# A change to a kernel

A Trainium2 kernel in raw Bass for eight cores. Each change is traced through the code before it is run; then its result is given, and at the end why.

## The inputs

From the reference program:

~~~python
D_MODEL = 4096
BATCH = 2
SEQ = 4096
DEPTH = 1
CHUNK = 64
Q_BLOCK = 128
D_MIX = D_MODEL
D_CONV = D_MIX // 2
CONV_WIDTH = 3
N_HEADS = 16
V_HEAD_DIM = 128
D_ATTN = N_HEADS * V_HEAD_DIM
QK_NOPE_DIM = 128
ROPE_DIM = 64
QK_HEAD_DIM = QK_NOPE_DIM + ROPE_DIM
Q_LORA = 1024
KV_LORA = 512
ROPE_THETA = 10000.0
NORM_EPS = 1e-6
ATTN_SCALE = QK_HEAD_DIM ** -0.5
PROJ_SIZES = (D_CONV, D_CONV, D_CONV, D_CONV, Q_LORA, KV_LORA, ROPE_DIM, D_ATTN)
D_IN_PROJ = sum(PROJ_SIZES)
PROJ_SPLITS = tuple(int(v) for v in np.cumsum(PROJ_SIZES)[:-1])
kernel_name = "hymba_shortconv_mla_hybrid_block"
def setup_inputs(seed: int = 0) -> dict:
    key = jax.random.key(seed)
    ks = jax.random.split(key, 12)
    nrm = jax.random.normal
    return {
        "x": nrm(ks[0], (BATCH, SEQ, D_MODEL), jnp.float32),
        "g_in": 1.0 + 0.02 * nrm(ks[1], (DEPTH, D_MODEL), jnp.float32),
        "w_in": nrm(ks[2], (DEPTH, D_MODEL, D_IN_PROJ), jnp.float32) * D_MODEL ** -0.5,
        "conv_w": nrm(ks[3], (DEPTH, CONV_WIDTH, D_CONV), jnp.float32) * CONV_WIDTH ** -0.5,
        "q_norm_g": 1.0 + 0.02 * nrm(ks[4], (DEPTH, Q_LORA), jnp.float32),
        "w_uq": nrm(ks[5], (DEPTH, Q_LORA, N_HEADS * QK_HEAD_DIM), jnp.float32) * Q_LORA ** -0.5,
        "kv_norm_g": 1.0 + 0.02 * nrm(ks[6], (DEPTH, KV_LORA), jnp.float32),
        "w_ukv": nrm(ks[7], (DEPTH, KV_LORA, N_HEADS * (QK_NOPE_DIM + V_HEAD_DIM)), jnp.float32) * KV_LORA ** -0.5,
        "w_out": nrm(ks[8], (DEPTH, D_MIX, D_MODEL), jnp.float32) * D_MIX ** -0.5,
        "g_final": 1.0 + 0.02 * nrm(ks[9], (D_MODEL,), jnp.float32),
    }
~~~

## The kernel

This version passes the check below. Parts that the changes do not touch are left out, as marked.

~~~python
import contextlib
import numpy as np
import concourse.bass as bass
import concourse.mybir as mybir
from concourse.bass_utils import run_bass_kernel_spmd
F32 = mybir.dt.float32
F32R = mybir.dt.float32r
BF16 = mybir.dt.bfloat16
AF = mybir.ActivationFunctionType
ALU = mybir.AluOpType
AX = mybir.AxisListType
NCORES = 8
D = 4096
S = 4096
EPS = 1e-6
ATTN_SCALE = 192 ** -0.5
KB = 1024
SB0 = 16640
Z_END = 207 * KB + 512
# ... lines 20 to 26 left out
PLAN = (
# ... lines 28 to 37 left out
PASSES = ((0, 4), (4, 8), (8, 16), (16, 24), (24, 32))
NP = len(PASSES)
X_AT = {at: (4 + 2 * i, 6 + 2 * i)
        for i, at in enumerate((5, 8, 14, 16, 18, 20, 28, 30, 32, 34, 40, 42, 44, 46))}
KG_OF_B = (4, 5, 6, 7, 0, 1, 2, 3)
# ... lines 43 to 46 left out
        self.step = step
        self.n = 0
        self.at = {}
# ... lines 50 to 55 left out
    def of(self, *name):
        return self.sem, self.at[name] if Count.final else self.at.get(name, 0)
    def now(self):
        return self.sem, self.n
# ... lines 60 to 62 left out
        self.seen = {}
    def wait_ge(self, sem, value):
        if value > self.seen.get(id(sem), 0):
            self.seen[id(sem)] = value
            self.e.wait_ge(sem, value)
# ... lines 68 to 77 left out
    def take(self, n):
        for s in self.spans:
            if s[0] + n <= s[1]:
                at = s[0]
                s[0] = (at + n + 63) // 64 * 64
                return at
        assert False, (n, self.spans)
# ... lines 85 to 101 left out
        self.stack = stack
        self.tiles = {}
        self.psum = stack.enter_context(nc.psum_tensor("ps", [128, 8, 512], F32))
# ... lines 105 to 108 left out
class Core:
    def __init__(self, sh, place):
        self.sh, self.place, self.d, self.psum = sh, place, sh.d, sh.psum
        self.nc = sh.nc
        self.tag = "_" + "abcd"[place]
        self.s0, self.n, self.blocks = PLAN[place]
# ... lines 115 to 120 left out
        s0, n, blocks = self.s0, self.n, self.blocks
        self.e0 = s0 + n
        self.eP = (self.e0 + 127) // 128 * 128
        self.eT = self.eP // 128
        self.n2 = n + 32
        self.nB = blocks[-1]
        self.nA = n - self.nB
        self.NG = len(blocks)
# ... lines 129 to 132 left out
        self.GRP = [(a, a + w) for a, w in zip(starts, blocks)]
# ... lines 134 to 143 left out
    def sb(self, name, off, shape, dt=F32, end=Z_END):
        nb_ = int(np.prod(shape)) * (2 if dt == BF16 else 4)
        assert off % 32 == 0 and off + nb_ <= end, (name, off, nb_, end)
        t = self.nc.alloc_sbuf_tensor_at(name + self.tag, [128] + list(shape), dt, offset=SB0 + off)
        self.at[name] = off
        return t
    def common(self, name, off, shape, dt=F32):
        if name not in self.sh.tiles:
            self.sh.tiles[name] = self.nc.alloc_sbuf_tensor_at(name, [128] + list(shape), dt, offset=SB0 + off)
        self.at[name] = off
        return self.sh.tiles[name]
    def zsb(self, zone, name, shape, dt=F32):
        return self.sb(name, zone.take(int(np.prod(shape)) * (2 if dt == BF16 else 4)), shape, dt)
    def place_tiles(self):
        n, n2, eP, eT, nA, nB = self.n, self.n2, self.eP, self.eT, self.nA, self.nB
        sb, zsb, common = self.sb, self.zsb, self.common
        self.at = {}
        Z_RB = 128 + 64 * n2
        Z_R = Z_RB + 8 * n2
        Z_K = Z_R + 28 * KB
        Z_P = Z_K + 3840
        Z_C = Z_END - 10 * eP
# ... lines 166 to 184 left out
        self.CKVN = sb("CKVN", Z_C, [4, eP], BF16)
        self.K2 = sb("K2", Z_C + 8 * eP, [eP], BF16)
# ... lines 187 to 198 left out
        self.acc = zsb(pz, "acc", [n])
        self.idst = zsb(pz, "idst", [128])
        self.sq0 = [sb("sq0_%d" % i, Z_RB + 4 * n * i, [2, n], BF16, Z_R) for i in range(2)]
        self.units = [(j, k0, k1) for k0, k1 in PASSES for j in range(2 * NF)]
# ... lines 203 to 231 left out
        self.CQG = sb("CQG", Z_P + 32 * n, [8, n], BF16)
        z3 = Zone((Z_P + 48 * n, Z_C))
        self.CSQ = zsb(z3, "CSQ", [2, n])
# ... lines 235 to 237 left out
        self.RQB = sb("RQB", Z_RB + 4 * n2, [n])
        az = Zone((Z_R + 4 * KB, Z_R + 16 * KB), (0, Z_RB + 4 * n2), *z3_after)
        self.VH = [zsb(az, "VH%d" % i, [eT, 256], BF16) for i in range(2)]
        self.KC = [zsb(az, "KC%d" % i, [2, 512], BF16) for i in range(self.NKC)]
        self.ACC = zsb(az, "ACC", [2, 512])
        self.ls = zsb(az, "ls", [2, 512], F32R)
# ... lines 244 to 255 stand in the diff
        self.WE = 2 if nA > 640 else 3
        wo_at = [Z_P + 32 * n + 4 * KB * i for i in range(self.WE)] + [Z_R + 4 * KB * i for i in (0, 4, 5, 6, 1, 2, 3)]
        self.WO = [sb("WO%d" % i, o, [2048], BF16) for i, o in enumerate(wo_at)]
# ... lines 259 to 262 left out
        if ya < Z_RB:
            rest = [(0, ya), (ya_end, Z_R), (wo_end, Z_END)]
        elif ya < Z_C:
            rest = [(0, Z_R), (wo_end, ya), (ya_end, Z_END)]
        else:
            rest = [(0, Z_R), (wo_end, Z_C), (ya_end, Z_END)]
# ... lines 269 to 297 left out
        def one(name, step=1):
# ... lines 299 to 304 left out
        self.T = one("products_done")
        self.V = one("vector_done")
        self.A = one("scalar_done")
        self.P = one("pool_done")
# ... lines 309 to 320 left out
        self.wq_in = ring("wq_in", 2)
        self.wkv_in = ring("wkv_in", 2)
# ... lines 323 to 332 left out
    def cut(self, b_, g):
        return self.psum[:, b_, 0:self.blocks[g]]
# ... lines 335 to 338 left out
        c0, c1 = self.cols(g)
# ... lines 340 to 355 left out
        for p, (k0, k1) in enumerate(PASSES):
# ... lines 357 to 373 left out
    def xtile(self, T):
        kind, tok, wd, col = self.ltiles[T]
        return self.XG[:, :, col:col + wd] if kind == "own" else self.xb[T % NXB][:, :, :]
    def lat_banks(self, T):
        return T % 4, 6 + T % 2
    def plan_attention(self):
        s0, GRP, blocks, NG = self.s0, self.GRP, self.blocks, self.NG
# ... lines 381 to 390 stand in the diff
        at = [next(i for i, x in enumerate(per) if x[0] == g) for g in range(NG)]
# ... lines 392 to 446 stand in the diff
    def r_before(self, p, g):
        us = [u for u in self.first_units + self.unit_order if u[0] == "r"]
        i = us.index(("r", p, g))
        return us[i - 1][1:] if i else None
    def last_of(self, kinds, p):
        return [u for u in self.first_units + self.unit_order if u[0] in kinds and u[1] == p][-1]
    def chunk(self, p, c):
        return self.KC[(p * ((self.eT + 3) // 4) + c) % self.NKC]
    def chunk_freed(self, p, c):
        n_ = p * ((self.eT + 3) // 4) + c - self.NKC
# ... lines 457 to 476 stand in the diff
    def abank(self, r, d, g):
        return (6 + self.GA * (2 * r + d) + g) % 8
    def bbank(self, ct, t_):
        return (6, 7, 0, 1)[t_] if ct % 2 == 0 else 2 + t_
    def last_x(self, p, g):
        return self.last_step[p * self.NG + g]
def pe_program(C, pe):
    held = {}
    def take(b, *frees):
        for count, name in held.get(b, ()):
            pe.wait_ge(*count.of(*name))
        held[b] = frees
# ... lines 489 to 495 left out
def pe_mm(pe, o, l, r, start, stop):
    return pe.e.matmul(o, l, r, start=start, stop=stop, skip_group_check=True)
def pe_opening(C, pe, take):
    T, V, A, NG, J = C.T, C.V, C.A, C.NG, C.J
    pe.wait_ge(*V.of("ones"))
    for _ in range(WARM[C.place]):
        pe_mm(pe, C.psum[:, 7, 0:128], C.ones16[:, :], C.ones16[:, :], True, True)
    C.nb = 0
    def product(p, j, g, b_, kc):
        k0, k1 = PASSES[p]
# ... lines 506 to 514 left out
    for p, (k0, k1) in enumerate(PASSES):
        k2 = k1 - (1 if p == 0 else 2)
        for kc in range(k0, k2):
# ... lines 518 to 547 left out
    T, V, NG = C.T, C.V, C.NG
    w = C.WS[i % 2]
    for g in range(NG):
        b_ = C.nb % 8
        C.nb += 1
        take(b_, (V, ("ev", i, g)))
        c0, c1 = C.cols(g, halo)
        for kc in range(32):
# ... lines 556 to 572 left out
    T, V = C.T, C.V
# ... lines 574 to 581 left out
        kind, tok, wd, col = C.ltiles[t]
# ... lines 583 to 586 left out
        for kc in range(32):
# ... lines 588 to 607 left out
    T, V = C.T, C.V
    kind, tok, wd, col = C.ltiles[t]
    pt = C.psum[:, b_, :].bitcast(BF16)
# ... lines 611 to 616 left out
def pe_queries(C, pe, take):
    T, V, A, NG, NM = C.T, C.V, C.A, C.NG, C.NM
    pend = []
    C.nb = 0
# ... lines 621 to 625 left out
    for i in range(24):
        m = i if i < 8 else i - 8
        w = C.WS[(64 + i) % 2]
        for g in range(NG):
# ... lines 630 to 649 left out
            if i < 8:
                pend.append((m, g, C.sq2[(m * NG + g) % 3][:, 0:b - a]))
            if i == 9 and g == 0:
                while pend:
# ... lines 654 to 780 stand in the diff
    i = 4 * r + kg // 2
    bk = C.abank(r, d, g)
    if kg == 0:
        take(bk, (V, ("ha", 2 * r + d)))
    pe.wait_ge(*C.wo_in[i % C.NW].of(i))
    for kcc in range(4):
        kc = 4 * kg + kcc
        if kc < 16:
            pe.wait_ge(*C.ya_in.of("all"))
        else:
            pe.wait_ge(*C.finished(kc, g))
        src = C.YA[:, kc, a:b] if kc < 16 else C.G[:, kc - 16, a:b]
        c = 256 * (kc % 8) + 128 * d
        m = pe_mm(pe, C.psum[:, bk, 0:b - a], C.WO[i % C.NW][:, c:c + 128], src, kc == 0, kc == 31)
    if g == C.GA - 1 and (kg == 7 or (d == 1 and kg % 2)):
        m.then_inc(*T(("oa", 2 * r + d) if kg == 7 else None, ("wo", i) if d == 1 else None))
def pe_out_a(C, pe, take):
    for r in range(16):
# ... lines 799 to 807 stand in the diff
        i = 64 + 8 * ct + kg
        k4 = KG_OF_B[kg]
# ... lines 810 to 813 left out
        t0, t1 = t_ * 128, (t_ + 1) * 128
# ... lines 815 to 831 left out
        for kg in range(8):
# ... lines 833 to 852 left out
    T, V, A = C.T, C.V, C.A
    made = 0
# ... lines 855 to 902 left out
    T, V, A = C.T, C.V, C.A
# ... lines 904 to 924 left out
    T, V, A = C.T, C.V, C.A
    act.wait_ge(*V.of("yc", 15))
    for t in range(C.NT):
        kind, tok, wd, col = C.ltiles[t]
# ... lines 929 to 950 left out
def act_queries(C, act):
    T, V, A, NG = C.T, C.V, C.A, C.NG
    act.wait_ge(*T.of("tr", C.NT - 1))
    for m in range(8):
        for g in range(NG):
# ... lines 956 to 960 left out
            act.e.activation(out=C.sq2[n % 3][:, 0:b - a], in_=C.cut(n % C.NM, g), func=AF.Square, scale=1.0).then_inc(*A(("sq2", m, g)))
    for m in range(16):
        for g in range(NG):
            a, b = C.GRP[g]
            if m == 1 and g == 0:
                act.wait_ge(*V.of("rq"))
                act.e.activation(out=C.RQB[:, :], in_=C.RQB[:, :], func=AF.Sqrt, scale=1.0 / 1024, bias=C.EPSA).then_inc(*A("rqs"))
            act.wait_ge(*V.of("qe", 8 + m, g))
# ... lines 969 to 1014 stand in the diff
            act.wait_ge(*T.of("pv", x - 1))
# ... lines 1016 to 1024 stand in the diff
        act.wait_ge(*V.of("ha", dt))
        if dt > 1:
            act.wait_ge(*V.of("aca", dt - 1))
        act.e.activation(out=(C.sqA if dt else C.acA)[:, :], in_=C.HA[dt][:, :], func=AF.Square, scale=1.0).then_inc(*A(("sqa", dt)))
    act.wait_ge(*T.of("nrm_a", C.GA - 1))
    for g in range(C.GA):
        a, b = C.GRP[g]
        act.e.activation(out=C.acA[:, a:b], in_=C.psum[:, 2 + g, 0:b - a], func=AF.Sqrt, scale=1.0 / D, bias=C.EPSA).then_inc(*A(("ra", g)))
    for ct in range(8):
        for t_ in range(TB):
# ... lines 1035 to 1059 left out
def dve_tt(dve, o, a, b, op):
    return dve.e.tensor_tensor(out=o, in0=a, in1=b, op=op)
# ... lines 1062 to 1076 left out
    T, V, A, NG = C.T, C.V, C.A, C.NG
# ... lines 1078 to 1094 left out
                    dve.e.tensor_copy(out=C.acc[:, :], in_=s0_[:, 0, :]).then_inc(*V(("add", c, 2)))
# ... lines 1096 to 1131 left out
                dve.e.tensor_copy(out=hi, in_=C.acc[:, :]).then_inc(*V("hi"))
# ... lines 1133 to 1152 left out
    T, V, A, NG, n2 = C.T, C.V, C.A, C.NG, C.n2
# ... lines 1154 to 1177 left out
        for g, o, c0, c1 in products(iC, True):
# ... lines 1179 to 1195 left out
        for g, o, c0, c1 in products(ih, True):
# ... lines 1197 to 1208 left out
    T, V, A = C.T, C.V, C.A
# ... lines 1210 to 1216 left out
        kind, tok, wd, col = C.ltiles[t]
# ... lines 1218 to 1231 left out
        st, cs, t1, t2, k_ = C.stat[t % 8], C.cst[t % 3], C.t1s[t % 2], C.t2s[t % 2], C.kr[t % 2]
# ... lines 1233 to 1265 left out
    kind, tok, wd, col = C.ltiles[t]
    pt = C.psum[:, b_, :].bitcast(BF16)
# ... lines 1268 to 1270 left out
def dve_queries(C, dve):
    T, V, A, NG, NM = C.T, C.V, C.A, C.NG, C.NM
# ... lines 1273 to 1286 left out
    for m in range(16):
        for g in range(NG):
            a, b = C.GRP[g]
            if m == 1 and g == 0:
# ... lines 1291 to 1297 left out
                q_ = n // 4
# ... lines 1299 to 1302 left out
                dve.wait_ge(*V.now())
                dve.wait_ge(*C.csq_in.of("all"))
                dve_tt(dve, C.CSQ[:, :, :], C.CSQ[:, :, :], C.RQB[:, :].unsqueeze(1).to_broadcast([128, 2, n]), ALU.mult).then_inc(*V("csq"))
            k = m * NG + g
            dve.wait_ge(*T.of("pj", 72 + m, g))
            if k >= 2:
                dve.wait_ge(*A.of("gate", *divmod(k - 2, NG)))
            dve_tt(dve, C.zt[(8 * NG + k) % 2][:, 0:b - a], C.cut(nb % NM, g), C.RB[:, 32 + a:32 + b], ALU.mult).then_inc(*V(("qe", 8 + m, g)))
# ... lines 1311 to 1352 stand in the diff
    dve.wait_ge(*V.now())
    dve.wait_ge(*A.of("gate", 15, C.NG - 1))
    dve.e.tensor_copy(out=C.onesr[:, :], in_=C.ones16[:, :]).then_inc(*V())
# ... lines 1356 to 1370 stand in the diff
    gate = C.G[:, 2 * p:2 * p + 2, a:b]
    dve.wait_ge(*A.of("inv", gb))
    dve_tt(dve, C.rl[:, :, 0:b - a], C.rl[:, :, 0:b - a], gate, ALU.mult).then_inc(*V(("rg", gb)))
    dve.wait_ge(*V.of("rg", gb))
    dve.wait_ge(*T.of("pv", C.NS - 1))
    dve_tt(dve, gate, C.psum[:, 4:6, 0:b - a], C.rl[:, :, 0:b - a], ALU.mult).then_inc(*V(("fin", gb)))
def dve_out_a(C, dve):
    T, V, A, GA, nA = C.T, C.V, C.A, C.GA, C.nA
# ... lines 1379 to 1398 left out
def dve_out_b(C, dve):
    T, V, A, TB, nA = C.T, C.V, C.A, C.TB, C.nA
# ... lines 1401 to 1443 left out
        for kg in range(8):
# ... lines 1445 to 1454 left out
        for t_ in range(TB):
# ... lines 1456 to 1458 left out
def pool_program(C, pool):
    T, V, A = C.T, C.V, C.A
    def load(o, i_):
        return pool.e.dma_start(out=o, in_=i_, max_dma_last_dim=8192)
# ... lines 1463 to 1468 left out
    for u in range(len(C.units)):
        if u in X_AT:
            k0, k1 = X_AT[u]
# ... lines 1472 to 1483 left out
    if C.NT > C.nown:
# ... lines 1485 to 1488 left out
            load_other(t)
        for t in range(C.nown, C.NT - NXB):
            pool.wait_ge(*T.of("lat", t))
# ... lines 1492 to 1498 stand in the diff
    def wcast(i):
        if i < 64:
            if i >= NWC:
                pool.wait_ge(*C.wbf_in[i % NWC].of(i - NWC))
            load(C.d["wbf"][i // 8, i % 8], C.d["w_out_t"][i // 8, i % 8]).then_inc(*C.wbf_in[i % NWC](i))
    pool.wait_ge(*V.of("ws", 351))
    load_wq(0, 0)
    load_wq(1, 0)
    load_wkv(0)
    pool.wait_ge(*T.of("pj", 86, C.NG - 1))
# ... lines 1509 to 1521 stand in the diff
        if kind in "kv" and u == C.last_of("kv", p):
            pool.wait_ge(*T.of(*u))
            load_wkv(p + 2)
    def finish(gb):
        p, g = divmod(gb, C.NG)
        a, b = C.GRP[g]
        gate = C.G[:, 2 * p:2 * p + 2, a:b]
        pool.wait_ge(*A.of("inv", gb))
        pool.e.tensor_tensor(out=C.rl[:, :, 0:b - a], in0=C.rl[:, :, 0:b - a], in1=gate, op=ALU.mult).then_inc(*C.P(("rg", gb)))
        pool.wait_ge(*C.P.of("rg", gb))
        pool.wait_ge(*A.of("oc", gb))
        pool.e.tensor_tensor(out=gate, in0=C.OC[gb % C.NOC][:, :, 0:b - a], in1=C.rl[:, :, 0:b - a], op=ALU.mult).then_inc(*C.P(("fin", gb)))
    for u in C.first_units:
        after(u)
    for x in range(C.NS):
# ... lines 1537 to 1547 stand in the diff
def sp_early(C, sp):
    sp.e.dma_start(out=C.g_in[:, :], in_=C.d["g_in_t"]).then_inc(*C.g_in_in("all"))
    for u in range(EARLY):
        sp_unit(C, sp, u)
def sp_unit(C, sp, u):
    j, k0, k1 = C.units[u]
    sp.e.dma_start(out=C.ust[u % C.NU][:, 0:k1 - k0, :],
                   in_=C.d["w_in_t"][j, :, k0 * 128:k1 * 128].rearrange("p (k t) -> p k t", k=k1 - k0)).then_inc(*C.ust_in[u % C.NU](u))
# ... lines 1556 to 1566 left out
    sp.e.dma_start(out=C.stg[q % 3][:, :, :], in_=C.d["w_in_t"][i, :, c * 1024:(c + 1) * 1024].rearrange("p (k t) -> p k t", k=8)).then_inc(*C.stg_in[q % 3](q))
# ... lines 1568 to 1571 left out
def sp_program(C, sp):
    T, V, A, TB, NW, nA, n = C.T, C.V, C.A, C.TB, C.NW, C.nA, C.n
# ... lines 1574 to 1618 left out
        sp.e.dma_start(out=d["ysp"][f, :, 0:n], in_=C.YC[f % 2][:, :]).then_inc(*C.ysp_out[f % 2](f))
# ... lines 1620 to 1663 left out
    for f in range(16):
        sp.e.dma_start(out=C.YA[:, f, :], in_=d["ysp"][f, :, 0:nA]).then_inc(*C.ya_in("all"))
    sp.wait_ge(*T.of(*C.last_made))
# ... lines 1667 to 1673 stand in the diff
    load_ra(0)
    load_ra(1)
    for r in range(16):
        for kg in range(1, 8, 2):
# ... lines 1678 to 1682 left out
        sp.e.dma_start(out=C.YB[:, f, :], in_=d["ysp"][f, :, nA:n]).then_inc(*C.yb_in("all"))
# ... lines 1684 to 1694 left out
        for kg in range(8):
# ... lines 1696 to 1712 left out
        for t_ in range(TB):
# ... lines 1714 to 1719 left out
BEFORE = {"act": act_early, "dve": dve_early, "pool": pool_early, "sp": sp_early}
# ... lines 1721 to 1728 left out
def emit(sh, cores, place_d, block):
    def run_all(ename, program, eng):
        early = BEFORE.get(ename)
# ... lines 1732 to 1736 left out
        only = [eng.engine]
# ... lines 1738 to 1751 left out
    def _(e):
        run_all("pe", pe_program, e)
    @block.scalar
    def _(e):
        run_all("act", act_program, e)
    @block.vector
    def _(e):
        run_all("dve", dve_program, e)
    @block.gpsimd
    def _(e):
        run_all("pool", pool_program, e)
    @block.sync
    def _(e):
        run_all("sp", sp_program, e)
def build_program():
    nc = bass.Bass("TRN2", target_bir_lowering=False)
    stack = contextlib.ExitStack()
    with stack:
        sh = Shared(nc, stack)
        def din(name, shape):
            sh.d[name] = nc.dram_tensor(name, list(shape), F32, kind="ExternalInput").ap()
        din("x_own", [128, 32 * NMAX])
        din("x_tile", [XTMAX, 128, 4096])
        din("x_halo", [128, 64])
        din("xres", [NBMAX // 128, 8, 128, 512])
        din("cs_key", [32, 128, 128])
# ... lines 1778 to 1784 stand in the diff
        din("g_q_t", [128, 8])
        din("g_kv_b", [128, 512])
# ... lines 1787 to 1796 left out
        cores = [Core(sh, k) for k in range(4)]
        for C in cores:
# ... lines 1799 to 1802 left out
def _tile_w(w, cols, kc):
    sub = w[:, cols]
    return np.ascontiguousarray(sub.reshape(kc, 128, len(cols)).transpose(1, 0, 2)).reshape(128, -1)
def _prep_weights(g_in, w_in, conv_w, q_norm_g, w_uq, kv_norm_g, w_ukv, w_out, g_final):
    w_in = w_in[0]
    ar = np.arange
# ... lines 1809 to 1817 left out
    w_in_t = np.empty((NT_IN, 128, 4096), np.float32)
    for i, cols in enumerate(tiles):
# ... lines 1820 to 1831 stand in the diff
        cols = np.concatenate([h0 * 256 + ar(128), h1 * 256 + ar(128), h0 * 256 + 128 + ar(128), h1 * 256 + 128 + ar(128)])
        w_ukv_t[pr] = _tile_w(w_ukv[0], cols, 4)
# ... lines 1834 to 1849 left out
def kernel(x, g_in, w_in, conv_w, q_norm_g, w_uq, kv_norm_g, w_ukv, w_out, g_final):
    x = np.asarray(x, np.float32)
    wts = _prep_weights(*(np.asarray(a, np.float32) for a in
# ... lines 1853 to 1859 stand in the diff
        s0, n, blocks = PLAN[k]
        nB = blocks[-1]
        nA = n - nB
# ... lines 1863 to 1887 left out
    for c in range(8):
        b, k = divmod(c, 4)
        s0, n, blocks = PLAN[k]
        nB = blocks[-1]
        nA = n - nB
# ... lines 1893 to 1896 left out
~~~

## The check

Each version is built for the chip and then run in the instruction-level simulator with its race detector on. The run must end, and the outputs must be finite and agree with the reference within bounds. A version can fail by a data race, a semaphore race, a deadlock, NaN or inf, wrong values, a read of memory that it has not written, or a refusal by the build. The simulator fills memory that was never written with NaN and refuses most reads of bytes that still belong to an earlier tile.

## Change 1, to the kernel above

~~~diff
--- before.py
+++ after.py
@@ -244,12 +244,13 @@
         self.rl = zsb(az, "rl", [2, 512])
         self.NOC = 2 if self.s0 == 0 else 1
         self.OC = [zsb(az, "OC%d" % i, [2, 512]) for i in range(self.NOC)]
+        self.raw = zsb(az, "raw", [512])
         self.qt = zsb(az, "qt", [2, 512])
         self.QN = [zsb(az, "QN%d" % i, [2, n], BF16) for i in range(2)]
         self.QR = [zsb(az, "QR%d" % i, [n], BF16) for i in range(2)]
         self.PT = [zsb(az, "PT%d" % i, [2, 512], BF16) for i in range(4)]
         self.onesr = zsb(az, "onesr", [128], F32R)
-        self.WQ = [sb("WQ%d" % i, Z_R + (16 + 8 * i) * KB, [8, 256], BF16) for i in range(2)]
+        self.WQ = [sb("WQ%d" % i, Z_R + (16 + 8 * i) * KB, [8, 256 - 128 * i], BF16) for i in range(2)]
         self.WKV = [sb("WKV%d" % i, Z_R + (20 - 20 * i) * KB, [4, 512], BF16) for i in range(2)]
         oz = Zone(*([t for t in az.left() if t[0] < Z_R or t[0] >= Z_K] + [(Z_C, Z_C + 8 * eP)]))
         self.YA = zsb(oz, "YA", [16, nA], BF16)
@@ -381,10 +382,13 @@
         per = []
         for g, (a, b) in enumerate(GRP):
             last_t = (s0 + b + 127) // 128
-            for j in range(last_t):
-                off = max(0, 128 * j - (s0 + a))
-                m1 = min(max(0, 128 * j + 64 - (s0 + a)), b - a)
-                per.append((g, j, off, m1, j == 0, j == last_t - 1))
+            for j0 in range(0, last_t, 2):
+                ti = []
+                for j in range(j0, min(j0 + 2, last_t)):
+                    off = max(0, 128 * j - (s0 + a))
+                    m1 = min(max(0, 128 * j + 64 - (s0 + a)), b - a)
+                    ti.append((j, off, m1))
+                per.append((g, ti, j0 == 0, j0 + 2 >= last_t))
         self.per = per
         SP_ = self.SP_ = len(per)
         self.NS = NS = 8 * SP_
@@ -392,55 +396,63 @@
         def uses(p):
             us = []
             for g in range(NG):
-                lead = min(at[g], 4 * g)
-                us += [(p * SP_ + lead, 0, ("q", p, g)), (p * SP_ + lead, 1, ("r", p, g))]
+                due = p * SP_ + min(at[g], 2 * g)
+                us += [(due, 0, ("q", p, g, 0)), (due, 1, ("q", p, g, 1)), (due, 2, ("r", p, g))]
             for c in range((self.eT + 3) // 4):
-                i = next(i for i, x in enumerate(per) if x[1] >= 4 * c)
-                us += [(p * SP_ + i, 2, ("k", p, c)), (p * SP_ + i, 3, ("v", p, 4 * c))]
+                due = p * SP_ + next(i for i, x in enumerate(per) if x[1][-1][0] >= 4 * c)
+                us += [(due, 3, ("k", p, c, 0)), (due, 4, ("k", p, c, 1))]
+                us += [(due + t // 2, 5 + t, ("v", p, 4 * c + t)) for t in (0, 2) if 4 * c + t < self.eT]
             return sorted(us)
-        self.last_step = [p * SP_ + i for p in range(8) for i, x in enumerate(per) if x[5]]
+        self.last_step = [p * SP_ + i for p in range(8) for i, x in enumerate(per) if x[3]]
         self.NGB = len(self.last_step)
         self.gb_of = [sum(1 for e in self.last_step if e < x) for x in range(NS)]
-        units = [(due, u, 0) for p in range(8) for due, _, u in uses(p)]
-        self.lead = lead = len(units) // 8
-        first, rest = units[:lead], units[lead:]
-        self.first_units = [u for _, u, _ in first]
-        end = rest[-1][0] - 6
-        pace = min((end + 0.0) / (len(rest) + self.NGB), SP_ / (lead + NG))
-        self.unit_at, self.done_at, self.late = {}, {u: -1 for u in self.first_units}, []
-        sums = [(self.last_step[gb] + 2, ("s", gb)) for gb in range(self.NGB - 1)]
-        x, k = 0.0, 0
-        order = []
-        while rest or sums:
-            xi = int(x)
-            if sums and (sums[0][0] <= xi or not rest):
-                order.append((max(xi, sums[0][0]), sums.pop(0)[1]))
-            else:
-                due, u, _ = rest.pop(0)
+        units = [(due, u) for p in range(8) for due, _, u in uses(p)]
+        L = len(units) // 8
+        def deal(lead):
+            first, rest = units[:lead], units[lead:]
+            sums = [(self.last_step[gb] + 2, ("s", gb, h)) for gb in range(self.NGB - 1) for h in range(2)]
+            pace = SP_ / (L + 1.0 * NG)
+            x, order, late = 0.0, [], []
+            while rest or sums:
+                xi = int(x)
+                if sums and (sums[0][0] <= xi or not rest):
+                    order.append((max(xi, sums[0][0]), sums.pop(0)[1]))
+                    x = max(x, order[-1][0]) + (0 if order[-1][1][2] else pace)
+                    continue
+                due, u = rest.pop(0)
                 order.append((max(xi, self.free_from(u)), u))
-                if order[-1][0] + 5 > due:
-                    self.late.append((u, due, order[-1][0]))
-            x = max(x, order[-1][0]) + pace
-        self.unit_order = [u for _, u in order]
-        for n_, (xi, u) in enumerate(order):
-            nxt = order[n_ + 1][0] if n_ + 1 < len(order) else NS
-            room = nxt - xi
-            if u[0] == "s":
-                shares = ((xi, (0,)),)
-            elif room >= 3 and xi + 1 < NS:
-                shares = ((xi, (0, 1)), (xi + 1, (2, 3)))
-            else:
-                shares = ((xi, (0, 1, 2, 3)),)
-            for at_, pieces in shares:
-                self.unit_at.setdefault(at_, []).extend((u, q) for q in pieces)
-            self.done_at[u] = shares[-1][0]
-        self.done_list = {}
-        for u in self.unit_order:
-            self.done_list.setdefault(self.done_at[u], []).append(u)
-        assert max(self.unit_at) < NS
-        self.bank_of = {u: 2 * (i % 4) for i, u in enumerate(self.first_units)}
-        self.bank_of.update({u: 6 for u in self.unit_order})
-        self.bank_of["s", self.NGB - 1] = 2
+                if order[-1][0] + 4 > due:
+                    late.append((u, due, order[-1][0]))
+                x = max(x, order[-1][0]) + pace
+            return [u for _, u in first], order, late
+        lead = L // 2
+        while True:
+            self.first_units, order, self.late = deal(lead)
+            if not self.late or lead > 2 * L:
+                break
+            lead += 1
+        self.lead = lead
+        self.units_at = [[] for _ in range(NS)]
+        for x, u in order:
+            self.units_at[x].append(u)
+        self.unit_order = [u for us in self.units_at for u in us]
+        self.bank_of = {u: i % 8 for i, u in enumerate(self.first_units)}
+        made = [x for x, u in order if u[0] != "s"][-1]
+        self.EB = [(0, 0)]
+        fill = [(kg, d, g) for kg in range(2 * (2 if self.nA > 640 else 3)) for d, g in self.EB]
+        room = list(range(made + 5, NS))
+        self.early_at = {}
+        for k_, f in enumerate(fill):
+            if room:
+                self.early_at.setdefault(room[k_ * len(room) // len(fill)], []).append(f)
+        self.early = {f for fs in self.early_at.values() for f in fs}
+        nu = 0
+        for x, us in enumerate(self.units_at):
+            for u in us:
+                self.bank_of[u] = 7 if x > made else 6 + nu % 2
+                nu += 1
+        for h in range(2):
+            self.bank_of["s", self.NGB - 1, h] = 2 + h
         self.last_made = [u for u in self.unit_order if u[0] != "s"][-1]
         self.last_q = [u for u in self.unit_order if u[0] == "r"][-1]
         self.WCE = max(1, int(NS * 0.85) // 64)
@@ -457,20 +469,19 @@
         if n_ < 0:
             return None
         q, d = divmod(n_, (self.eT + 3) // 4)
-        return q * self.SP_ + max(i for i, x in enumerate(self.per) if x[1] < 4 * d + 4)
+        return q * self.SP_ + max(i for i, x in enumerate(self.per) if x[1][0][0] < 4 * d + 4)
     def free_from(self, u):
         if u[0] in "qr":
             return 0 if u[1] < 2 else (u[1] - 1) * self.SP_
         if u[0] == "v":
             return 0 if u[1] < 2 else (u[1] - 1) * self.SP_
         x = self.chunk_freed(u[1], u[2])
-        return 0 if x is None else max(0, x - 1)
+        return 0 if x is None else x
     def step(self, x):
         p, i = divmod(x, self.SP_)
         return (p,) + tuple(self.per[i])
     def masked(self, x):
-        p, g, j, off, m1, first, last = self.step(x)
-        return m1 > off
+        return [(i, off, m1) for i, (j, off, m1) in enumerate(self.step(x)[2]) if m1 > off]
     def finished(self, kc, g):
         gb = (kc - 16) // 2 * self.NG + g
         return (self.V if gb == self.NGB - 1 else self.P).of("fin", gb)
@@ -654,127 +665,87 @@
                     sums(*pend.pop(0))
 def pe_half(C, pe, o, l, r, at, start):
     return pe.e.matmul(o, l[at:at + 64], r[at:at + 64], start=start, stop=True, skip_group_check=True, tile_position=(at, 0))
-def unit_products(C, u):
-    b_ = C.bank_of[u]
-    if u[0] in "qr":
-        kind, p, g = u
-        a, b = C.GRP[g]
-        w = C.WQ["qr".index(kind)]
-        return [((C.cut(b_, g), w[:, kc, 0:128], C.CQG[:, kc, a:b]), (C.cut(b_ + 1, g), w[:, kc, 128:256], C.CQG[:, kc, a:b]))
-                for kc in range(8)]
-    if u[0] == "k":
-        _, p, c = u
-        c0, c1 = 512 * c, min(512 * c + 512, C.eP)
-        w = C.WKV[p % 2]
-        return [((C.psum[:, b_, 0:c1 - c0], w[:, kc, 0:128], C.CKVN[:, kc, c0:c1]),
-                 (C.psum[:, b_ + 1, 0:c1 - c0], w[:, kc, 128:256], C.CKVN[:, kc, c0:c1])) for kc in range(4)]
-    _, p, t0 = u
-    w = C.WKV[p % 2]
-    m = min(4, C.eT - t0) // 2
-    out = []
-    for i in range(m):
-        c0, c1 = (t0 + i) * 128, (t0 + m + i) * 128
-        out += [((C.psum[:, b_, 256 * i:256 * i + 256], C.CKVN[:, kc, c0:c0 + 128], w[:, kc, 256:512]),
-                 (C.psum[:, b_ + 1, 256 * i:256 * i + 256], C.CKVN[:, kc, c1:c1 + 128], w[:, kc, 256:512])) for kc in range(4)]
-    return out
-def pe_piece(C, pe, take, u, q):
+def pe_unit(C, pe, take, u):
     T, V, A = C.T, C.V, C.A
     b_ = C.bank_of[u]
-    if u[0] == "s":
-        gb = u[1]
-        w = C.blocks[gb % C.NG]
-        take(b_, (A, ("ln", gb)))
-        take(b_ + 1, (A, ("ln", gb)))
-        pe.wait_ge(*V.of("ls", gb))
-        for i in range(2):
-            m = pe_mm(pe, C.psum[:, b_ + i, 0:w], C.onesr[:, :], C.ls[:, i, 0:w], True, True)
-        m.then_inc(*T(u))
+    kind, p = u[:2]
+    if kind == "s":
+        w = C.blocks[p % C.NG]
+        take(b_, (A, ("ln", p, u[2])))
+        pe.wait_ge(*V.of("ls", p))
+        pe_mm(pe, C.psum[:, b_, 0:w], C.onesr[:, :], C.ls[:, u[2], 0:w], True, True).then_inc(*T(u))
         return
-    if q == 0:
-        ev = (V if u[0] in "qr" else A, u)
-        take(b_, ev)
-        take(b_ + 1, ev)
-        if u[0] in "qr":
-            pe.wait_ge(*C.wq_in["qr".index(u[0])].of(u[1]))
-        else:
-            pe.wait_ge(*C.wkv_in[u[1] % 2].of(u[1]))
-    elif q == 2:
-        pe.wait_ge(*T.of("half", u))
-    ops = unit_products(C, u)
-    m2 = len(ops) // 2
-    lo, hi = (0, 64) if q < 2 else (64, 0)
-    for i in range(q % 2 * m2, q % 2 * m2 + m2):
-        x0, x1 = ops[i]
-        pe_half(C, pe, *x0, lo, q < 2 and i == 0)
-        m = pe_half(C, pe, *x1, hi, q < 2 and i == 0)
-    if q % 2:
-        m.then_inc(*T(("half", u) if q == 1 else u))
-def pe_scores(C, pe, take, x, swapped):
+    take(b_, (V if kind == "q" else A, u))
+    if kind in "qr":
+        a, b = C.GRP[u[2]]
+        i = "qr".index(kind)
+        c = 128 * u[3] if kind == "q" else 0
+        pe.wait_ge(*C.wq_in[i].of(p))
+        for kc in range(8):
+            m = pe_mm(pe, C.cut(b_, u[2]), C.WQ[i][:, kc, c:c + 128], C.CQG[:, kc, a:b], kc == 0, kc == 7)
+    elif kind == "k":
+        c0, c1 = 512 * u[2], min(512 * u[2] + 512, C.eP)
+        w = C.WKV[p % 2]
+        pe.wait_ge(*C.wkv_in[p % 2].of(p))
+        for kc in range(4):
+            m = pe_mm(pe, C.psum[:, b_, 0:c1 - c0], w[:, kc, 128 * u[3]:128 * u[3] + 128], C.CKVN[:, kc, c0:c1], kc == 0, kc == 3)
+    else:
+        w = C.WKV[p % 2]
+        pe.wait_ge(*C.wkv_in[p % 2].of(p))
+        for i in range(min(2, C.eT - u[2])):
+            t0 = (u[2] + i) * 128
+            for kc in range(4):
+                m = pe_mm(pe, C.psum[:, b_, 256 * i:256 * i + 256], C.CKVN[:, kc, t0:t0 + 128], w[:, kc, 256:512], kc == 0, kc == 3)
+    m.then_inc(*T(u))
+def pe_scores(C, pe, take, x):
     T, V, A, P = C.T, C.V, C.A, C.P
-    p, g, j, off, m1, first, last = C.step(x)
+    p, g, ti, first, last = C.step(x)
     a, b = C.GRP[g]
-    o = [C.psum[:, 2 * (x % 2) + i, off:b - a] for i in range(2)]
-    k_ = C.chunk(p, j // 4)
-    k0 = j % 4 * 128
-    q_ = C.QN[p % 2]
-    if swapped:
-        pe.wait_ge(*T.of("q3", x))
-        pe_half(C, pe, o[0], k_[:, 0, k0:k0 + 128], q_[:, 0, a + off:b], 64, False)
-        pe_half(C, pe, o[1], k_[:, 1, k0:k0 + 128], q_[:, 1, a + off:b], 0, False).then_inc(*T(("qk", x)))
-        return
-    for i in range(2):
-        take(2 * (x % 2) + i, (A, ("exp", x)))
-    pe.wait_ge(*V.of("q", p, g))
+    for h in range(2):
+        pe.wait_ge(*V.of("q", p, g, h))
+    for i, (j, off, m1) in enumerate(ti):
+        k_ = C.chunk(p, j // 4)
+        k0 = j % 4 * 128
+        for h in range(2):
+            take(2 * i + h, (A, ("exp", x, i)))
+            pe.wait_ge(*A.of("k", p, j // 4, h))
+            pe_mm(pe, C.psum[:, 2 * i + h, off:b - a], k_[:, h, k0:k0 + 128], C.QN[p % 2][:, h, a + off:b], True, False)
     pe.wait_ge(*P.of("r", p, g))
-    pe.wait_ge(*A.of("k", p, j // 4))
-    pe_half(C, pe, o[0], k_[:, 0, k0:k0 + 128], q_[:, 0, a + off:b], 0, True)
-    pe_half(C, pe, o[1], k_[:, 1, k0:k0 + 128], q_[:, 1, a + off:b], 64, True)
     r_ = C.QR[p % 2]
-    pe_half(C, pe, o[0], C.K2[:, j * 128:j * 128 + 128], r_[:, a + off:b], 0, False)
-    pe_half(C, pe, o[1], C.K2[:, j * 128:j * 128 + 128], r_[:, a + off:b], 64, False).then_inc(*T(("q3", x)))
-def pe_values(C, pe, take, x, second):
+    for i, (j, off, m1) in enumerate(ti):
+        k_ = C.K2[:, j * 128:j * 128 + 128]
+        pe_half(C, pe, C.psum[:, 2 * i, off:b - a], k_, r_[:, a + off:b], 0, False)
+        pe_half(C, pe, C.psum[:, 2 * i + 1, off:b - a], k_, r_[:, a + off:b], 64, False).then_inc(*T(("qk", x, i)))
+def pe_values(C, pe, take, x):
     T, V, A = C.T, C.V, C.A
-    p, g, j, off, m1, first, last = C.step(x)
+    p, g, ti, first, last = C.step(x)
     w = C.blocks[g]
     gb = C.gb_of[x]
-    v_, t_ = C.VH[p % 2], C.PT[x % 4]
-    if second:
-        pe.wait_ge(*T.of("pv1", x))
-    else:
-        if first:
-            free = (V, ("fin", gb)) if gb == C.NGB - 1 else (A, ("oc", gb))
-            take(4, free)
-            take(5, free)
-        pe.wait_ge(*A.of("exp", x))
-        if C.masked(x):
-            pe.wait_ge(*V.of("ms", x))
-        pe.wait_ge(*A.of("v", p, j // 4 * 4))
-    at0 = 0 if (x + second) % 2 == 0 else 64
-    start = first and not second
-    pe_half(C, pe, C.psum[:, 4, off:w], v_[:, j, 0:128], t_[:, 0, off:w], at0, start)
-    m = pe_half(C, pe, C.psum[:, 5, off:w], v_[:, j, 128:256], t_[:, 1, off:w], 64 - at0, start)
-    m.then_inc(*T(("pv", x) if second else ("pv1", x)))
+    if first:
+        free = (V, ("fin", gb)) if gb == C.NGB - 1 else (A, ("oc", gb))
+        take(4, free)
+        take(5, free)
+    for i, (j, off, m1) in enumerate(ti):
+        pe.wait_ge(*A.of("exp", x, i))
+        if m1 > off:
+            pe.wait_ge(*V.of("ms", x, i))
+        pe.wait_ge(*A.of("v", p, j // 2 * 2))
+        for h in range(2):
+            m = pe_mm(pe, C.psum[:, 4 + h, off:w], C.VH[p % 2][:, j, 128 * h:128 * h + 128], C.PT[2 * (x % 2) + i][:, h, off:w],
+                      first and i == 0, last and i == len(ti) - 1)
+    m.then_inc(*T(("pv", x)))
 def pe_attention(C, pe, take):
-    T = C.T
     for u in C.first_units:
-        for q in range(4):
-            pe_piece(C, pe, take, u, q)
-    for x in range(2):
-        pe_scores(C, pe, take, x, False)
-    for x in range(2):
-        pe_scores(C, pe, take, x, True)
+        pe_unit(C, pe, take, u)
+    pe_scores(C, pe, take, 0)
     for x in range(C.NS):
-        pieces = C.unit_at.get(x, ())
-        pe_values(C, pe, take, x, False)
-        if x + 2 < C.NS:
-            pe_scores(C, pe, take, x + 2, False)
-        pe_values(C, pe, take, x, True)
-        for u, q in pieces[:1]:
-            pe_piece(C, pe, take, u, q)
-        if x + 2 < C.NS:
-            pe_scores(C, pe, take, x + 2, True)
-        for u, q in pieces[1:]:
-            pe_piece(C, pe, take, u, q)
+        if x + 1 < C.NS:
+            pe_scores(C, pe, take, x + 1)
+        for u in C.units_at[x]:
+            pe_unit(C, pe, take, u)
+        for kg, d, g in C.early_at.get(x, ()):
+            pe_a(C, pe, take, 0, kg, d, g)
+        pe_values(C, pe, take, x)
 def pe_a(C, pe, take, r, kg, d, g):
     T, V = C.T, C.V
     a, b = C.GRP[g]
@@ -799,9 +770,11 @@
         for kg in range(8):
             for d in range(2):
                 for g in range(C.GA):
-                    pe_a(C, pe, take, r, kg, d, g)
+                    if r > 0 or (kg, d, g) not in C.early:
+                        pe_a(C, pe, take, r, kg, d, g)
             if r == 0 and kg == 1:
-                pe_piece(C, pe, take, ("s", C.NGB - 1), 0)
+                for h in range(2):
+                    pe_unit(C, pe, take, ("s", C.NGB - 1, h))
 def pe_out_b(C, pe, take):
     T, V, A, TB, NW = C.T, C.V, C.A, C.TB, C.NW
     def product(ct, kg, t_):
@@ -969,46 +942,56 @@
             act.e.activation(out=C.G[:, m, a:b], in_=C.zt[(8 * NG + m * NG + g) % 2][:, 0:b - a], func=AF.Silu, scale=1.0).then_inc(*A(("gate", m, g)))
 def act_evict(C, act, u):
     T, V, A, P = C.T, C.V, C.A, C.P
-    if u[0] in "qr":
+    kind, p = u[:2]
+    if kind == "q":
         return
     b_ = C.bank_of[u]
     act.wait_ge(*T.of(*u))
-    if u[0] == "s":
-        gb = u[1]
-        w = C.blocks[gb % C.NG]
-        if gb > 0:
-            act.wait_ge(*P.of("fin", gb - 1))
-        act.e.activation(out=C.rl[:, :, 0:w], in_=C.psum[:, b_:b_ + 2, 0:w], func=AF.Ln, scale=1.0).then_inc(*A(("ln", gb)))
-        act.wait_ge(*A.of("ln", gb))
-        act.e.activation(out=C.rl[:, :, 0:w], in_=C.rl[:, :, 0:w], func=AF.Exp, scale=-1.0).then_inc(*A(("inv", gb)))
-    elif u[0] == "k":
-        _, p, c = u
+    if kind == "s":
+        w = C.blocks[p % C.NG]
+        if p > 0 and u[2] == 0:
+            act.wait_ge(*P.of("fin", p - 1))
+        act.e.activation(out=C.rl[:, u[2], 0:w], in_=C.psum[:, b_, 0:w], func=AF.Ln, scale=1.0).then_inc(*A(("ln", p, u[2])))
+        if u[2] == 1:
+            act.wait_ge(*A.of("ln", p, 1))
+            act.e.activation(out=C.rl[:, :, 0:w], in_=C.rl[:, :, 0:w], func=AF.Exp, scale=-1.0).then_inc(*A(("inv", p)))
+    elif kind == "r":
+        a, b = C.GRP[u[2]]
+        if C.r_before(p, u[2]) is not None:
+            act.wait_ge(*P.of("r", *C.r_before(p, u[2])))
+        act.e.activation(out=C.raw[:, 0:b - a], in_=C.cut(b_, u[2]), func=AF.Copy, scale=1.0).then_inc(*A(u))
+    elif kind == "k":
+        c = u[2]
         w = min(512 * c + 512, C.eP) - 512 * c
         x = C.chunk_freed(p, c)
         if x is not None:
-            act.wait_ge(*T.of("qk", x))
-        act.e.activation(out=C.chunk(p, c)[:, :, 0:w], in_=C.psum[:, b_:b_ + 2, 0:w], func=AF.Copy, scale=1.0).then_inc(*A(u))
+            act.wait_ge(*T.of("qk", x, len(C.step(x)[2]) - 1))
+        act.e.activation(out=C.chunk(p, c)[:, u[3], 0:w], in_=C.psum[:, b_, 0:w], func=AF.Copy, scale=1.0).then_inc(*A(u))
     else:
-        _, p, t0 = u
-        m = min(4, C.eT - t0) // 2
+        m = min(2, C.eT - u[2])
         if p >= 2:
             act.wait_ge(*T.of("pv", (p - 1) * C.SP_ - 1))
-        act.e.activation(out=C.VH[p % 2][:, t0:t0 + 2 * m, :].rearrange("p (a t) d -> p a (t d)", a=2),
-                         in_=C.psum[:, b_:b_ + 2, 0:256 * m], func=AF.Copy, scale=1.0).then_inc(*A(u))
+        act.e.activation(out=C.VH[p % 2][:, u[2]:u[2] + m, :], in_=C.psum[:, b_, 0:256 * m].rearrange("p (t d) -> p t d", t=m),
+                         func=AF.Copy, scale=1.0).then_inc(*A(u))
 def act_attention(C, act):
     T, V, A, P = C.T, C.V, C.A, C.P
     for u in C.first_units:
         act_evict(C, act, u)
     act.wait_ge(*A.of("gate", 15, C.NG - 1))
     for x in range(C.NS):
-        p, g, j, off, m1, first, last = C.step(x)
+        p, g, ti, first, last = C.step(x)
         w = C.blocks[g]
-        sp = 2 * (x % 2)
-        act.wait_ge(*T.of("qk", x))
-        if x >= 4:
-            act.wait_ge(*T.of("pv", x - 4))
-            act.wait_ge(*V.of("sum", x - 4))
-        act.e.activation(out=C.PT[x % 4][:, :, off:w], in_=C.psum[:, sp:sp + 2, off:w], func=AF.Exp, scale=ATTN_SCALE).then_inc(*A(("exp", x)))
+        if x >= 2:
+            act.wait_ge(*T.of("pv", x - 2))
+        for i, (j, off, m1) in enumerate(ti):
+            act.wait_ge(*T.of("qk", x, i))
+            if x >= 2 and i < len(C.step(x - 2)[2]):
+                act.wait_ge(*V.of("sum", x - 2, i))
+            act.e.activation(out=C.PT[2 * (x % 2) + i][:, :, off:w], in_=C.psum[:, 2 * i:2 * i + 2, off:w], func=AF.Exp,
+                             scale=ATTN_SCALE).then_inc(*A(("exp", x, i)))
+        if x > 0:
+            for u in C.units_at[x - 1]:
+                act_evict(C, act, u)
         gb = C.gb_of[x] - 1
         if first and gb >= 0:
             w = C.blocks[gb % C.NG]
@@ -1016,9 +999,10 @@
             if gb >= C.NOC:
                 act.wait_ge(*P.of("fin", gb - C.NOC))
             act.e.activation(out=C.OC[gb % C.NOC][:, :, 0:w], in_=C.psum[:, 4:6, 0:w], func=AF.Copy, scale=1.0).then_inc(*A(("oc", gb)))
-        for u in C.done_list.get(x - 2, ()):
-            act_evict(C, act, u)
-    act_evict(C, act, ("s", C.NGB - 1))
+    for u in C.units_at[C.NS - 1]:
+        act_evict(C, act, u)
+    for h in range(2):
+        act_evict(C, act, ("s", C.NGB - 1, h))
 def act_out(C, act):
     T, V, A, TB = C.T, C.V, C.A, C.TB
     for dt in range(32):
@@ -1311,42 +1295,36 @@
             nb += 1
         dve_tile(C, dve, 72 + m + 2)
 def dve_evict(C, dve, u):
-    if u[0] not in "qr":
+    if u[0] != "q":
         return
-    T, V, P = C.T, C.V, C.P
-    kind, p, g = u
+    T, V = C.T, C.V
+    _, p, g, h = u
     a, b = C.GRP[g]
-    b_ = C.bank_of[u]
-    ps = C.psum[:, b_:b_ + 2, 0:b - a]
     dve.wait_ge(*T.of(*u))
-    if kind == "q":
-        if p >= 2:
-            dve.wait_ge(*T.of("qk", C.last_x(p - 2, g)))
-        dve_tt(dve, C.QN[p % 2][:, :, a:b], ps, C.RQB[:, a:b].unsqueeze(1).to_broadcast([128, 2, b - a]), ALU.mult).then_inc(*V(u))
-    else:
-        if C.r_before(p, g) is not None:
-            dve.wait_ge(*P.of("r", *C.r_before(p, g)))
-        dve_tt(dve, C.qt[:, :, 0:b - a], ps, C.CSQ[:, :, a:b], ALU.mult).then_inc(*V(u))
-def dve_sum(C, dve, x):
+    if p >= 2:
+        dve.wait_ge(*T.of("qk", C.last_x(p - 2, g), len(C.step(C.last_x(p - 2, g))[2]) - 1))
+    dve_tt(dve, C.QN[p % 2][:, h, a:b], C.cut(C.bank_of[u], g), C.RQB[:, a:b], ALU.mult).then_inc(*V(u))
+def dve_sums(C, dve, x):
     T, V, A = C.T, C.V, C.A
-    p, g, j, off, m1, first, last = C.step(x)
+    p, g, ti, first, last = C.step(x)
     w = C.blocks[g]
-    acc, pt = C.ACC[:, :, off:w], C.PT[x % 4][:, :, off:w]
-    dve.wait_ge(*A.of("exp", x))
-    if C.masked(x):
-        dve.wait_ge(*V.of("ms", x))
-    if first:
-        if x > 0:
-            dve.wait_ge(*V.of("ls", C.gb_of[x] - 1))
-        dve.e.tensor_copy(out=acc, in_=pt).then_inc(*V(("sum", x)))
-    else:
-        dve.wait_ge(*V.of("sum", x - 1))
-        dve_tt(dve, acc, acc, pt, ALU.add).then_inc(*V(("sum", x)))
+    gb = C.gb_of[x]
+    for i, (j, off, m1) in enumerate(ti):
+        acc, pt = C.ACC[:, :, off:w], C.PT[2 * (x % 2) + i][:, :, off:w]
+        dve.wait_ge(*A.of("exp", x, i))
+        if m1 > off:
+            dve.wait_ge(*V.of("ms", x, i))
+        if first and i == 0:
+            if gb > 0:
+                dve.wait_ge(*V.of("ls", gb - 1))
+            dve.e.tensor_copy(out=acc, in_=pt).then_inc(*V(("sum", x, i)))
+        else:
+            dve.wait_ge(*(V.of("sum", x, i - 1) if i else V.of("sum", x - 1, len(C.step(x - 1)[2]) - 1)))
+            dve_tt(dve, acc, acc, pt, ALU.add).then_inc(*V(("sum", x, i)))
     if last:
-        gb = C.gb_of[x]
-        dve.wait_ge(*V.of("sum", x))
+        dve.wait_ge(*V.of("sum", x, len(ti) - 1))
         if gb > 0:
-            dve.wait_ge(*T.of("s", gb - 1))
+            dve.wait_ge(*T.of("s", gb - 1, 1))
         dve.e.tensor_copy(out=C.ls[:, :, 0:w], in_=C.ACC[:, :, 0:w]).then_inc(*V(("ls", gb)))
 def dve_attention(C, dve):
     T, V, A = C.T, C.V, C.A
@@ -1356,15 +1334,17 @@
     for u in C.first_units:
         dve_evict(C, dve, u)
     for x in range(C.NS):
-        p, g, j, off, m1, first, last = C.step(x)
-        if C.masked(x):
-            dve.wait_ge(*A.of("exp", x))
-            dve.e.memset(C.PT[x % 4][64:128, :, off:m1], 0.0).then_inc(*V(("ms", x)))
         if x > 0:
-            dve_sum(C, dve, x - 1)
-        for u in C.done_list.get(x - 2, ()):
-            dve_evict(C, dve, u)
-    dve_sum(C, dve, C.NS - 1)
+            dve_sums(C, dve, x - 1)
+        for i, off, m1 in C.masked(x):
+            dve.wait_ge(*A.of("exp", x, i))
+            dve.e.memset(C.PT[2 * (x % 2) + i][64:128, :, off:m1], 0.0).then_inc(*V(("ms", x, i)))
+        if x > 0:
+            for u in C.units_at[x - 1]:
+                dve_evict(C, dve, u)
+    dve_sums(C, dve, C.NS - 1)
+    for u in C.units_at[C.NS - 1]:
+        dve_evict(C, dve, u)
     gb = C.NGB - 1
     p, g = divmod(gb, C.NG)
     a, b = C.GRP[g]
@@ -1492,7 +1472,7 @@
             load_other(t + NXB)
     def load_wq(i, p):
         if p < 8:
-            load(C.WQ[i][:, :, :], C.d["w_uq_t"][2 * p + i].rearrange("p (k c) -> p k c", k=8)).then_inc(*C.wq_in[i](p))
+            load(C.WQ[i][:, :, :], C.d["w_uq_t"][p, :, 2048 * i:2048 + 1024 * i].rearrange("p (k c) -> p k c", k=8)).then_inc(*C.wq_in[i](p))
     def load_wkv(p):
         if p < 8:
             load(C.WKV[p % 2][:, :, :], C.d["w_ukv_t"][p].rearrange("p (k c) -> p k c", k=4)).then_inc(*C.wkv_in[p % 2](p))
@@ -1509,13 +1489,21 @@
     load_wkv(1)
     nwc = 0
     def after(u):
-        kind, p, g = u
+        kind, p = u[:2]
         if kind == "r":
-            a, b = C.GRP[g]
-            pool.wait_ge(*V.of(*u))
+            a, b = C.GRP[u[2]]
+            w = b - a
+            pool.wait_ge(*A.of(*u))
+            pool.e.tensor_tensor(out=C.qt[:, 0, 0:w], in0=C.raw[:, 0:w], in1=C.CSQ[:, 0, a:b], op=ALU.mult).then_inc(*C.P())
+            for r in range(0, 128, 32):
+                o = r + 32 if r % 64 == 0 else r - 32
+                pool.wait_ge(*C.P.now())
+                pool.e.tensor_tensor(out=C.qt[o:o + 32, 1, 0:w], in0=C.raw[r:r + 32, 0:w], in1=C.CSQ[r:r + 32, 1, a:b], op=ALU.mult).then_inc(*C.P())
+            pool.wait_ge(*C.P.now())
             if p >= 2:
-                pool.wait_ge(*T.of("qk", C.last_x(p - 2, g)))
-            pool.e.tensor_tensor(out=C.QR[p % 2][:, a:b], in0=C.qt[:, 0, 0:b - a], in1=C.qt[:, 1, 0:b - a], op=ALU.add).then_inc(*C.P(u))
+                x = C.last_x(p - 2, u[2])
+                pool.wait_ge(*T.of("qk", x, len(C.step(x)[2]) - 1))
+            pool.e.tensor_tensor(out=C.QR[p % 2][:, a:b], in0=C.qt[:, 0, 0:w], in1=C.qt[:, 1, 0:w], op=ALU.add).then_inc(*C.P(u))
         if kind in "qr" and u == C.last_of(kind, p):
             pool.wait_ge(*T.of(*u))
             load_wq("qr".index(kind), p + 1)
@@ -1537,11 +1525,16 @@
         if x % C.WCE == 0:
             wcast(nwc)
             nwc += 1
-        for u in C.done_list.get(x - 2, ()):
-            if u[0] == "s":
+        for u in C.units_at[x - 1] if x else ():
+            if u[0] != "s":
+                after(u)
+            elif u[2]:
                 finish(u[1])
-            else:
-                after(u)
+    for u in C.units_at[C.NS - 1]:
+        if u[0] != "s":
+            after(u)
+        elif u[2]:
+            finish(u[1])
     while nwc < 64:
         wcast(nwc)
         nwc += 1
@@ -1667,7 +1660,7 @@
     for i in range(C.WE, C.WE + 4):
         load_wo(i)
     sp.wait_ge(*T.of("pv", C.NS - 1))
-    sp.wait_ge(*T.of("s", C.NGB - 1))
+    sp.wait_ge(*T.of("s", C.NGB - 1, 1))
     for i in range(C.WE + 4, NW):
         load_wo(i)
     sp.e.dma_start(out=C.gfin[:, :], in_=d["gfin_t"]).then_inc(*C.gfin_in("all"))
@@ -1778,7 +1771,7 @@
         din("cs_own", [128, 2 * NMAX])
         din("w_ckv", [16, 128, 1152])
         din("w_in_t", [NT_IN, 128, 4096])
-        din("w_uq_t", [16, 128, 2048])
+        din("w_uq_t", [8, 128, 3072])
         din("w_ukv_t", [8, 128, 2048])
         din("w_out_t", [8, 8, 128, 2048])
         din("g_in_t", [128, 32])
@@ -1820,12 +1813,11 @@
         w_in_t[i] = _tile_w(w_in, cols, 32)
     wc = w_in[:, 9216:9792]
     w_ckv = np.ascontiguousarray(wc.reshape(16, 2, 128, 576).transpose(0, 2, 1, 3)).reshape(16, 128, 1152)
-    w_uq_t = np.empty((16, 128, 2048), np.float32)
-    turned = np.concatenate([ar(32, 64), ar(32)])
+    w_uq_t = np.empty((8, 128, 3072), np.float32)
     for p in range(8):
         h0, h1 = 2 * p * 192, 2 * p * 192 + 192
-        w_uq_t[2 * p] = _tile_w(w_uq[0], np.concatenate([h0 + ar(128), h1 + ar(128)]), 8)
-        w_uq_t[2 * p + 1] = _tile_w(w_uq[0], np.concatenate([h0 + 128 + ar(64), h1 + 128 + ar(64), h0 + 128 + turned, h1 + 128 + turned]), 8)
+        w_uq_t[p, :, :2048] = _tile_w(w_uq[0], np.concatenate([h0 + ar(128), h1 + ar(128)]), 8)
+        w_uq_t[p, :, 2048:] = _tile_w(w_uq[0], np.concatenate([h0 + 128 + ar(64), h1 + 128 + ar(64)]), 8)
     w_ukv_t = np.empty((8, 128, 2048), np.float32)
     for pr in range(8):
         h0, h1 = 2 * pr, 2 * pr + 1
@@ -1853,7 +1845,7 @@
                           (g_in, w_in, conv_w, q_norm_g, w_uq, kv_norm_g, w_ukv, w_out, g_final)))
     c_, s_ = _rope()
     wts["cs_key"] = np.ascontiguousarray(np.concatenate([c_, c_, s_, -s_], axis=1)).reshape(32, 128, 128)
-    cs_t = np.stack([np.concatenate([c_.T] * 4, axis=0), np.concatenate([-s_.T, s_.T] * 2, axis=0)], axis=1)
+    cs_t = np.stack([np.concatenate([c_.T] * 4, axis=0), np.concatenate([s_.T, -s_.T] * 2, axis=0)], axis=1)
     in_maps = []
     for c in range(8):
         b, k = divmod(c, 4)
~~~

### Trace

1. The diff in order.
 - Tiles: new `raw` (2 KiB per partition) in zone `az`; `WQ[1]` shrinks to `[8,128]`.
 - `per` now holds pairs of key tiles. Units become single-bank ("q" and "k" per half, "r" alone, "v" two tiles). `deal` schedules them; `early_at` puts output products in bank 6.
 - `chunk_freed`, `free_from` and `masked` follow the pairs.
 - PE: `pe_unit`, `pe_scores` and `pe_values` use full 128-row products. `pe_out_a` skips the early ones.
 - ScalarE: `act_evict` copies "r" to `raw`; exp per tile.
 - VectorE: evicts only "q"; `dve_sums`.
 - Pool: rope in `after`, `finish` on half 1.
 - SP waits on `("s", gb, 1)`. Host: `w_uq_t` is `[8,128,3072]`, sine sign swapped.

2. Weights. `load_wq(i,p)` slices `2048*i:2048+1024*i`: 0:2048 for i=0 and 2048:3072 for i=1. With k=8 the widths are 256 and 128, matching both `WQ` tiles. `WQ[1]` spans Z_R+24 to 26 KiB, `WKV[0]` 20 to 24, `WQ[0]` 16 to 20. No overlap.

3. Rope values. For r=0, o=32 and `CSQ[0:32,1]` is now +s, so rows 32..63 receive x_low·s. For r=32, o=0 the factor is -s, so rows 0..31 receive -x_high·s. r=64 gives o=96 and r=96 gives o=64. Added to raw·c, this equals the removed `turned` product with [-s, s]. The values hold.

4. Are the Pool operands legal and ordered? Both inputs start at the same partition, all are in SBUF, and starts are multiples of 32. The Trainium skill's GPSIMD page warns that consecutive Pool instructions do not order the Q7 cores. Each shifted product follows `pool.wait_ge(*C.P.now())`, and another such wait precedes the add. The next unit's `qt` write waits for A of its "r", and ScalarE waits `P.of("r", *C.r_before(...))` before that copy, so the previous add has finished. That covers `raw` and `qt`. `CSQ`: Pool waited `T.of("pj", 86, NG-1)`, which stands behind `take` waits on late `qe` evictions, all after `csq`.

5. Does `raw` land on a live earlier tile? It is written by ScalarE in `first_units`, before `act.wait_ge(*A.of("gate", 15, ...))`. The PE has finished the query products by then. The last `zt` reads are ScalarE's own, issued earlier. Which span of `az` receives `raw` depends on left-out `PLAN` and `z3_after`. A clash cannot be shown, though this is a less guarded write than the old VectorE one to `qt`, which stood behind a gate wait.

6. Scores. For step x, banks 0,1 hold tile 0 and banks 2,3 hold tile 1. `take(2*i+h, (A, ("exp", x, i)))` makes the next step wait for that exp. The full product has start=True; the half product then adds with start=False on the same columns `off:b-a`. Can row tiles collide in a bank? The halves at rows 0 and 64 go to banks 2i and 2i+1, never the same one. Each shares its rows with the preceding full product on its bank, and the Trainium skill's TensorE page says matmuls complete in program order. The old `half` and `q3` waits guarded two different row tiles on one bank; that pattern is gone.

7. Values. The first tile j=0 has off=0 and start=True over all of w, so the bank bits are cleared once. Tile 1, for example off=128 at s0=0, accumulates on written columns. `PT[2*(x%2)+i]` is reused at x+2 behind `pv x-2` and `sum x-2,i`. If step x-2 had one tile, slot 1 was last used at x-4, which the monotone counts already cover.

8. Masks. `memset` follows `exp`, and the PE waits `ms`. `dve_sums(x-1)` now precedes the masks of x; the PE needs `ms x` only in values x, while the sums of x-1 need exp x-1, `ms x-1` and VectorE's own earlier sum or `ls`, and a group's last step also needs `T.of("s", gb - 1, 1)` before its `ls` copy, a product that the PE issues before values x. No cycle.

9. Does the schedule deadlock? A unit at x is produced after scores x+1 and evicted in iteration x+1, by ScalarE after exp x+1 or, for "q", by VectorE. It can therefore serve scores x+2. `deal` seeks four steps of slack and raises `lead` until none is late. A chunk's free point is `x`; the PE issues scores x before the units of step x. No cycle there.

10. Sums. `s(gb)` is due at last+2 and evicted at last+3 at the earliest; `oc(gb)` comes at last+1, so `finish` has it. With NOC=1, `oc(gb)` needs `fin(gb-1)`, so `s(gb-1)` must be issued no later than last(gb). With both halves at last+2, two steps per group just suffice, and the core at s0=0, with the short groups, has NOC=2. Could a `free_from` jump delay a sum past that? `x = max(x, order[-1][0])` permits jumps, but `pace` is SP_/(L+NG), exactly one head pair of units and sums per SP_. The sizes that settle it are left out; no failing trip is shown.

11. Early products. Bank 6 is `abank(0,0,0)`=6. They start at made+5, and units after `made` use bank 7 only. kg runs below 2·WE, so i<WE, and kc reaches at most 23, whose `finished` covers head pairs 0..3. `YA` is loaded ahead of SP's `pv NS-1` wait, so the PE does not wait on itself. `pe_out_a` skips exactly `C.early`, so nothing is added twice.

12. Final sum. Banks 2 and 3, each with its own `ln`; `inv` waits `ln(p,1)`. `rl` half 0 waits `fin(p-1)`, which covers half 1 by queue order. Closed.

13. "v" units. Two starts in one bank: the second clears bits only after the first 256 columns are complete, so their data stays. `VH` eviction waits `pv` of head pair p-2's last step. Closed.

14. Weighing. No printed line yields a certain fault. Residual risks are `raw`'s placement against query-phase tiles (race or space) and a late sum under NOC=1 (deadlock). The riskiest new access is the Pool's partition-shifted `qt` write, closed by `pool.wait_ge(*C.P.now())`. The forecast is that the version passes.

Verdict before the run: it passes the check (chance of passing: 64 in 100).

### Result

The version passed the check. It also gave the right result on a Trainium2 chip.

## Why change 1 passed

A near version failed with a data race:

~~~text
RaceCondition: Serialization hazard (Pool instruction with Q7 core 2 writing SBUF partitions 32-47 then Pool instruction with Q7 core 0 writing SBUF partitions 32-47): the earlier instruction is Pool instruction #30 and engine Pool is only synchronized with Pool instructions through #4 when the current instruction issues; two Q7 cores both reading, or both writing, the same 16 SBUF partitions at the same time can corrupt data and hang the Pool engine (seen on trn2 hardware). Make the Pool engine wait for the earlier instruction's completion before it issues the current one.
Earlier instruction:
[cut]
~~~

From that version to this one:

~~~diff
--- before.py
+++ after.py
@@ -412,5 +412,5 @@
             first, rest = units[:lead], units[lead:]
             sums = [(self.last_step[gb] + 2, ("s", gb, h)) for gb in range(self.NGB - 1) for h in range(2)]
-            pace = SP_ / (L + 2.0 * NG)
+            pace = SP_ / (L + 1.0 * NG)
             x, order, late = 0.0, [], []
             while rest or sums:
@@ -1498,4 +1498,5 @@
             for r in range(0, 128, 32):
                 o = r + 32 if r % 64 == 0 else r - 32
+                pool.wait_ge(*C.P.now())
                 pool.e.tensor_tensor(out=C.qt[o:o + 32, 1, 0:w], in0=C.raw[r:r + 32, 0:w], in1=C.CSQ[r:r + 32, 1, a:b], op=ALU.mult).then_inc(*C.P())
             pool.wait_ge(*C.P.now())
~~~

The place most at risk is Pool's partition-shifted product in `after`. The full product into `qt[:, 0, 0:w]` covers 128 partitions, so core 2 writes partitions 32-47. The first shifted product (r=0) has `o = 32`; cores count from the operand's start, so core 0 writes the same partitions 32-47. The columns differ (`qt[:, 0]` against `qt[:, 1]`), yet that gives no protection.

The deciding rule comes from the message: two Q7 cores must not both read, or both write, the same 16 partitions at once. The skill's GPSIMD page adds only that Pool instructions do not order the cores against each other, in its case for reads of fresh bytes.

This version has `pool.wait_ge(*C.P.now())` inside the loop, so each shifted product issues after the previous Pool instruction has completed. The near version lacked it and failed with exactly that core 2, core 0 write pair; #30 is likely the full product, since the rest of the message is cut. Its reads clash too: at r=32 core 0 reads `raw` 32-47, which core 2 read before. The wait after the loop stood in both versions and protects the final add. The pace edit touches no Pool operand. The near version on a chip: not run.

The trace in hindsight. The forecast was right. Step 4 decided it, by quoting the in-loop wait and the unordered cores, though it spoke of data order and not of two cores on one 16-partition group.

Step 9 is false in "raises `lead` until none is late": the loop also stops at `lead > 2 * L`, even with late units left. Step 7 slips in its indices: ScalarE's write at step x waits for `pv x-2` and `sum x-2,i`, so a tile reused at x+2 waits for `pv x` and `sum x,i`; its conclusion holds.

Steps 5 and 10 leave doubts on left-out lines (`PLAN`, `z3_after`); step 4's `CSQ` order and step 11's `YA` load rest partly on left-out lines too. The passing run settles those for these shapes in the simulator; the chip gave the right result in its run.

To carry over. When a Pool compute instruction gets an operand starting at another partition than its neighbour's, map Q7 cores from each operand's start, and check for a completion wait wherever two cores read, or write, the same 16 partitions, even in different columns.
